# A change to a kernel

A Trainium2 kernel in Tile. Each change is traced through the code before it is run; then its result is given, and at the end why.

## The inputs

From the reference program:

~~~python
D_MODEL = 1024
BATCH = 1
SEQ = 1024
DEPTH = 2
A_HEADS = 4
A_DK = 64
A_DV = 128
B_HEADS = 4
B_DK = 128
B_DV = 128
B_CONV = 5
C_WIDTH = 512
C_CONV = 31
D_HEADS = 8
D_DH = 64
D_GROUPS = ((128, 1), (512, 4), (2048, 16))
REL_BUCKETS = 32
REL_MAX_DIST = 1024
CHUNK = 64
EPS = 1e-6
NEG = -1e30
MIX_EVEN = A_HEADS * A_DV + B_HEADS * B_DV
MIX_ODD = C_WIDTH + D_HEADS * D_DH
B_QKV = B_HEADS * (2 * B_DK + B_DV)
EVEN_SPLITS = (A_HEADS * A_DK, A_HEADS * A_DK, A_HEADS * A_DV, A_HEADS * A_DV, 4 * A_HEADS, B_QKV, 4 * B_HEADS, MIX_EVEN)
ODD_SPLITS = (C_WIDTH, C_WIDTH, D_HEADS * D_DH, D_HEADS * D_DH, D_HEADS * D_DH, MIX_ODD)
EVEN_IN = sum(EVEN_SPLITS)
ODD_IN = sum(ODD_SPLITS)
N_EVEN = (DEPTH + 1) // 2
N_ODD = DEPTH // 2
kernel_name = 'bidir_hybrid_mlstm_gdn_conformer_dilated'
_drawn_inputs = setup_inputs
def setup_inputs(seed: int = 0) -> dict:
    key = jax.random.key(seed)
    ks = jax.random.split(key, 24)
    f32 = jnp.float32
    def nrm(k, shape, sd):
        return jax.random.normal(k, shape, f32) * sd
    forget_b = jnp.linspace(3.0, 6.0, A_HEADS, dtype=f32)
    m_gate_b = jnp.concatenate([nrm(ks[6], (N_EVEN, 2, A_HEADS), 0.1), forget_b + nrm(ks[7], (N_EVEN, 2, A_HEADS), 0.1)], axis=1)
    dt = jnp.exp(jax.random.uniform(ks[8], (N_EVEN, 2, B_HEADS), f32, math.log(1e-3), math.log(1e-1)))
    dt_bias = dt + jnp.log(-jnp.expm1(-dt))
    a_log = jnp.log(jax.random.uniform(ks[9], (N_EVEN, 2, B_HEADS), f32, 1.0, 16.0))
    return {
        'x': nrm(ks[0], (BATCH, SEQ, D_MODEL), 1.0),
        'c': nrm(ks[1], (BATCH, D_MODEL), 1.0),
        'norm_g': 1.0 + nrm(ks[2], (DEPTH, D_MODEL), 0.02),
        'ada_w': nrm(ks[3], (DEPTH, D_MODEL, 3 * D_MODEL), D_MODEL ** -0.5),
        'ada_b': nrm(ks[4], (DEPTH, 3 * D_MODEL), 0.02),
        'ev_w_in': nrm(ks[5], (N_EVEN, D_MODEL, EVEN_IN), D_MODEL ** -0.5),
        'ev_m_gate_b': m_gate_b,
        'ev_dn_dt_bias': dt_bias,
        'ev_dn_a_log': a_log,
        'ev_dn_conv_w': nrm(ks[10], (N_EVEN, B_CONV, B_QKV), B_CONV ** -0.5),
        'ev_m_norm_g': 1.0 + nrm(ks[11], (N_EVEN, A_HEADS * A_DV), 0.02),
        'ev_dn_norm_g': 1.0 + nrm(ks[12], (N_EVEN, B_HEADS * B_DV), 0.02),
        'ev_w_out': nrm(ks[13], (N_EVEN, MIX_EVEN, D_MODEL), MIX_EVEN ** -0.5),
        'od_w_in': nrm(ks[14], (N_ODD, D_MODEL, ODD_IN), D_MODEL ** -0.5),
        'od_dw_w': nrm(ks[15], (N_ODD, C_CONV, C_WIDTH), C_CONV ** -0.5),
        'od_dw_b': nrm(ks[16], (N_ODD, C_WIDTH), 0.02),
        'od_ln_g': 1.0 + nrm(ks[17], (N_ODD, C_WIDTH), 0.02),
        'od_ln_b': nrm(ks[18], (N_ODD, C_WIDTH), 0.02),
        'od_w_out': nrm(ks[19], (N_ODD, MIX_ODD, D_MODEL), MIX_ODD ** -0.5),
        'rel_bias': nrm(ks[20], (REL_BUCKETS, D_HEADS), 0.5),
        'final_g': 1.0 + nrm(ks[21], (D_MODEL,), 0.02),
    }
def setup_inputs(seed=0):
    import zlib
    import numpy as np
    out = dict(_drawn_inputs(seed))
    spreads = {}
    factors = {'norm_g': 3.313,
     'ev_m_norm_g': 8.0,
     'ev_dn_norm_g': 8.0,
     'od_dw_b': 8.0,
     'od_ln_g': 8.0,
     'od_ln_b': 8.0,
     'final_g': 2.746}
    for name, (base, spread) in spreads.items():
        noise = np.random.default_rng([zlib.crc32(name.encode()), seed]).standard_normal(out[name].shape)
        drawn = base * np.exp(spread * noise) if base else spread * noise
        out[name] = jnp.asarray(drawn.astype(out[name].dtype))
    for name, factor in factors.items():
        out[name] = (out[name] * factor).astype(out[name].dtype)
    return out
~~~

## The kernel

This version passes the check below. Parts that the changes do not touch are left out, as marked.

~~~python
from contextlib import ExitStack
import numpy as np
import concourse.bass as bass
import concourse.tile as tile
from concourse import mybir
from concourse.masks import make_identity
from concourse._compat import with_exitstack
F32 = mybir.dt.float32
F32R = mybir.dt.float32r
AF = mybir.ActivationFunctionType
ALU = mybir.AluOpType
AX = mybir.AxisListType
PSUM = bass.MemoryType.PSUM
DRAM = bass.MemoryType.DRAM
P = 128
T = 1024
D = 1024
KT = 8
NCH = 8
# ... lines 20 to 28 left out
def consts():
    sel = np.zeros((P, 2), np.float32)
    for r in range(P):
        if r % 32 < 4:
            sel[r, 0] = 1.0
        elif r % 32 < 8:
            sel[r, 1] = 1.0
# ... lines 36 to 38 left out
    onehot = (t5_bucket(rel)[None, :] == np.arange(32)[:, None]).astype(np.float32)
    times = np.concatenate([(np.abs(r1) <= 64).astype(np.int64), (np.abs(r2) <= 64).astype(np.int64) + (r2 % 4 == 0)])
    seen = np.where(times == 0, 1e30, -np.log(np.maximum(times, 1).astype(np.float64))).astype(np.float32)[None, :]
    return {"sel": sel, "onehot": onehot, "seen": seen}
# ... lines 43 to 50 stand in the diff
    cst = pool("cst", 1)
    pg = pool("pg", 1)
    wk = pool("wk", 2)
    dr = pool("dr", 1, DRAM)
    psi = pool("psi", 2, PSUM)
    psw_s = ExitStack()
    psw = psw_s.enter_context(tc.tile_pool(name="psw", bufs=6, space=PSUM))
    def right(name, bufs):
        st = ExitStack()
        return st, st.enter_context(tc.tile_pool(name=name, bufs=bufs, side="right"))
    PAGES = {"h": 16, "a": 8, "k": 4, "b": 3}
    def page(name, shape=(P, T), dt=F32, tag="b"):
        return pg.tile(list(shape), dt, tag=tag, name=name, bufs=PAGES[tag])
    BANKS = {"t": 1, "A": 2, "B": 2, "C": 1}
    banks = {}
    def bank(name, shape=(P, 512), tag="t"):
        if not banks:
            return psw.tile(list(shape), F32, tag="w", name=name)
        return banks["pool"].tile(list(shape), F32, tag=tag, name=name, bufs=BANKS[tag])
    def ibank(name, shape=(P, 512)):
        return psi.tile(list(shape), F32, tag="in", name=name)
    def f(ap):
        return ap.bitcast(F32)
    def low():
        return tc.high_priority(-100000)
    def behind(ins, first):
        tc.add_manual_dep(ins, first.name, mybir.DependencyInfo(mybir.DependencyClass.NoSync, mybir.DependencyReason.DATA),
# ... lines 78 to 81 left out
    def nm(s):
        uid[0] += 1
        return f"{s}_{uid[0]}"
    def htile(name):
        return wk.tile([P, 512], F32, tag="h", name=nm(name), bufs=3)
    def half(hf):
        return slice(hf * 512, hf * 512 + 512)
    def mm(o, l, r, s, e):
        return nc.tensor.matmul(o, lhsT=l, rhs=r, start=s, stop=e).ins
# ... lines 91 to 97 left out
    def powh(dst, src, n, pos=False):
        nc.gpsimd.tensor_tensor(out=dst, in0=src, in1=expo[:, 1 if pos else 0, 0:n], op=ALU.pow)
    def tr(o, i):
        k = i.shape[0]
        nc.tensor.transpose(o, i, ident[:k, :k])
# ... lines 103 to 115 left out
    def load_ada(c0, tag):
        r = []
        for k2 in range(2):
            shape = [P, 4, 256]
            t_ = page(nm("ada"), shape, tag=tag) if tag else pst.tile(shape, F32, tag="ada", name=nm("ada"), bufs=6)
            nc.sync.dma_start(out=t_, in_=ada_w[0, k2 * 512:k2 * 512 + 512, c0:c0 + 256].rearrange("(k p) c -> p k c", p=P))
            r.append(t_)
        return r
    vec = cst.tile([P, P], F32, name="vec")
    b_ = bank("vecps")
# ... lines 126 to 128 left out
    C_C, C_NG, C_MG, C_DG, C_DWB, C_LG, C_LB, C_AB = 0, 8, 24, 28, 32, 36, 40, 44
# ... lines 130 to 135 left out
    def ada_sum(tiles, name):
        acc = htile(name)[:, 0:256]
        for k in range(KT):
            w_ = tiles[k // 4][:, k % 4, :]
# ... lines 140 to 145 left out
        ps = bank(nm("adaps"))
# ... lines 147 to 176 left out
    def wsplit(w_ap, name):
        raw = wk.tile([P, KT, P], F32, tag="wraw", name=nm("wraw"))
        hi = wk.tile([P, KT, P], F32R, tag="whi", name=nm("whi"))
        lo = wk.tile([P, KT, P], F32R, tag="wlo", name=nm("wlo"))
# ... lines 181 to 186 left out
        nc.scalar.copy(out=hi, in_=raw)
        nc.gpsimd.tensor_tensor(out=lo, in0=raw, in1=f(hi), op=ALU.subtract)
        return hi, lo
    def prod(ps, w, hT_h, ks):
        (hi, lo), (hhi, hlo) = w, hT_h
        for k in ks:
            mm(ps, hi[:, k, :], hhi[k], k == 0, False)
            mm(ps, hi[:, k, :], hlo[k], False, False)
            pace["mm"] = mm(ps, lo[:, k, :], hhi[k], False, k == KT - 1)
    def project(w, hT, name, use):
        for hf in range(2):
            ps = ibank(nm(name))
            prod(ps, w, hT[hf], range(KT))
            use(hf, ps)
    w0 = ev_w_in[0]
    def in0(c0, name, use):
        project(wsplit(w0[:, c0:c0 + P], name), hT, name, use)
    ada = [[]]
    for i in range(2):
        ada[0].append(load_ada(1024 * i, "h"))
        load_x(2 * i)
        load_x(2 * i + 1)
    wgr = pst.tile([P, KT, 32], F32, name="wgr")
    nc.sync.dma_start(out=wgr[:, :, 0:16], in_=w0[:, 1536:1552].rearrange("(k p) c -> p k c", p=P))
    nc.sync.dma_start(out=wgr[:, :, 16:32], in_=w0[:, 3088:3104].rearrange("(k p) c -> p k c", p=P))
    wghi = page("wghi", (P, KT, P), F32R)
    wglo = page("wglo", (P, KT, P), F32R)
    zg = page("zg", (P, KT, P))
    nc.gpsimd.memset(zg, 0.0)
    junk0 = page("junk0", tag="k")
    def scale_x(ti):
        r = token_rms(xts[ti], junk0)
        if ti < 4 or ti % 2:
            nc.scalar.mul(out=xts[ti], in_=xts[ti], mul=r)
        else:
            nc.vector.tensor_scalar(out=xts[ti], in0=xts[ti], scalar1=r, scalar2=None, op0=ALU.mult)
    for ti in range(4):
# ... lines 224 to 226 left out
            ada_cols(0, ada_sum(tiles, "ada"), b0)
# ... lines 228 to 231 left out
    nc.scalar.copy(out=wghi, in_=zg)
# ... lines 233 to 250 left out
    for ti in range(4, 8):
# ... lines 252 to 254 left out
    hT = [alloc_hT(0) for _ in range(2)]
# ... lines 256 to 261 left out
        for w_, ps in zip(group, gps[hf]):
# ... lines 263 to 266 left out
    for ti in range(4, 8):
# ... lines 268 to 277 left out
    b_ = bank("cwps")
# ... lines 279 to 292 left out
    ssq = cst.tile([P, NCH, 4], F32, name="ssq")
    ivr = cst.tile([P, NCH, 4], F32, name="ivr")
    def conv_in():
        xp = page(nm("xp"), (P, T + 4))
# ... lines 297 to 300 left out
        w_ = lambda j: cw[:, j * 12 + cidx:j * 12 + cidx + 1]
# ... lines 302 to 307 left out
        for hf in range(2):
            y_ = y[:, half(hf)]
            for j in range(5):
                t_ = y_ if j == 0 else htile("cv")
# ... lines 312 to 321 left out
    def turn(src, q, tag="t"):
        b_ = bank(nm("turn"), tag=tag)
# ... lines 324 to 338 left out
    right_a, pa = right("pa", 1)
    g_row = dr.tile([2, D], F32, name="g_row")
    def modulation():
        for l, c0 in ((0, 2048), (0, 2560), (1, 0), (1, 1024), (1, 512), (1, 1536), (1, 2048), (1, 2560)):
            acc = pa.tile([P, 512], F32, tag="macc", name=nm("macc"), bufs=1)
            for k in range(KT):
                t_ = pa.tile([P, 512], F32, tag="ada", name=nm("ada"), bufs=2)
# ... lines 346 to 370 left out
    for hf in range(2):
        nc.scalar.activation(out=Pg[:, half(hf)], in_=gps[hf][0], func=AF.Identity, scale=gv[:, 1:2], bias=gv[:, 5:6])
    xps = []
    for h in range(2):
        xp, use = conv_in()
        for hf in range(2):
# ... lines 377 to 383 left out
        xp, use = conv_in()
# ... lines 385 to 395 left out
        for r_, pos in zip(rst, (0, P - 1)):
# ... lines 397 to 437 left out
    def bc8(t_, r0=0):
# ... lines 439 to 448 left out
    nc.scalar.mul(out=nmu[0:8], in_=cs2[0:8], mul=-1.0)
# ... lines 450 to 468 left out
    for src, dst in ((cs1, col1), (cs2, col2)):
# ... lines 470 to 498 left out
    def dn_scales():
        nc.vector.tensor_scalar(out=ssk, in0=ssk, scalar1=4.0 * EPS, scalar2=None, op0=ALU.add)
        fl = lambda t_: t_.rearrange("p a b -> p (a b)")
# ... lines 502 to 508 left out
        nc.vector.tensor_tensor(out=ckef, in0=cc, in1=kef, op=ALU.mult)
    def decays(B_, d, ch):
        sel_mask(B_, d)
# ... lines 512 to 519 stand in the diff
        tcs = slice(ch * P, ch * P + P)
        KK = bank(nm("KK"), (P, 4, P), "B")
        for h in range(4):
            mm(KK[:, h, :], kT[h][:, tcs], kT[h][:, tcs], True, True)
        B_ = pn.tile([P, 8, P], F32, tag="N", name=nm("N"), bufs=4)
        nc.sync.dma_start(out=B_, in_=gc_d[:, tcs].rearrange("(o r) l -> o r l", o=1).to_broadcast([P, 8, P]))
        for d in range(2):
            decays(B_[:, 4 * d:4 * d + 4, :], d, ch)
            for h in range(4):
                u = 4 * d + h
# ... lines 530 to 566 stand in the diff
        in0(1552 + h * P, "dq", use)
        y = page(nm("qT"))
        conv5(xp, h, y)
        nc.sync.dma_start(out=qT_d[h], in_=y)
        for q in range(2):
            squares(turn(y, q, tags[q]), ssq, q, h)
    def dn_v(h):
        xp, use = conv_in()
        in0(2576 + h * P, "dv", use)
        y = page(nm("vT"))
        (conv5s if h in () else conv5)(xp, 8 + h, y)
        for q in range(2):
            b_ = turn(y, q)
            t_ = htile("vt")
# ... lines 581 to 587 left out
    def gate_chunk(cidx):
# ... lines 589 to 595 left out
        if cidx < 4:
            u_ = page(nm("mo"))
# ... lines 598 to 603 left out
    right_m, pm = right("pm", 1)
    right_n, pn = right("pn", 1)
    dn_scales()
    for ch in range(NCH):
        dn_system(ch)
    right_n.close()
    right_b, pb = right("pb", 1)
    NL = pb.tile([P, 64, 64], F32, name="NL")
    mq = [page(f"mq{j}", tag="a") for j in range(2)]
    mk = [page(f"mk{j}", tag="a") for j in range(2)]
    oml_d = dr.tile([NCH, P, 4, P], F32, name="oml_d")
# ... lines 615 to 617 left out
    def mlstm_weights(ch):
        tcs = slice(ch * P, ch * P + P)
        Ss = [bank(nm("S"), (P, 2, P), "A") for e in range(2)]
        for q in range(2):
            for e in range(2):
                hp = slice(e * 64, e * 64 + 64)
                mm(Ss[e][:, q, :], mk[q][hp, tcs], mq[q][hp, tcs], True, True)
        for d in range(2):
            E = etile("Em")
# ... lines 627 to 634 left out
    def mlstm_step(j):
        for d in range(2):
            ch = j if d == 0 else NCH - 1 - j
            tcs = slice(ch * P, ch * P + P)
            E = etile("E")
# ... lines 640 to 649 left out
            for q in range(2):
                for e in range(2):
                    h = 2 * q + e
                    hp = slice(e * 64, e * 64 + 64)
# ... lines 654 to 665 left out
            for h in range(4):
                o_ = om[:, h, :]
                src = pss[h % 2][:, h // 2, 0:P]
# ... lines 669 to 712 left out
        for ch in visits[0:4]:
# ... lines 714 to 718 left out
    for step, n in ((dn_q, 0), (m_q, 0), (dn_q, 1), (m_q, 1), (dn_q, 2), (m_k, 0), (dn_q, 3), (m_k, 1), (m_v, 0), (m_v, 1), (m_v, 2), (m_v, 3), (mlstm, 0), (dn_v, 0), (dn_v, 1), (dn_inverse, 0), (dn_v, 2), (dn_v, 3)):
        step(n)
    G1 = (None,None,4,6)
    for cidx, j in enumerate(G1):
# ... lines 723 to 728 stand in the diff
    right_c, pc = right("pc", 2)
    qT = []
    for h in range(4):
        qT.append(page(f"qT{h}", tag="a"))
        nc.sync.dma_start(out=qT[h], in_=qT_d[h])
    ogd = [page(f"ogd{q}", (P, 2, 4, P), tag="a") for q in range(4)]
    at_d = dr.tile([2, NCH, P, 4, P], F32, name="at_d")
    Sst = [None, None]
    seen2 = set()
    def dn_step(j):
        for d in range(2):
            ch = j if d == 0 else NCH - 1 - j
            tcs = slice(ch * P, ch * P + P)
            u8 = slice(4 * d, 4 * d + 4)
            fb, sb = slice(64 * d, 64 * d + 64), slice(64 - 64 * d, 128 - 64 * d)
            Y = pc.tile([P, 4, P], F32, tag="Y", name=nm("Y"))
# ... lines 745 to 753 stand in the diff
                mm(ps[sb, h, :], aux[fb, 1, h, :], aux[fb, 0, h, :], True, True)
            nc.scalar.copy(out=aux[sb, 0], in_=ps[sb])
            ps = bank(nm("T2"), (P, 4, 64), "C")
            for h in range(4):
                mm(ps[fb, h, :], aux[sb, 0, h, :], Y[sb, h, sb], True, True)
            nc.scalar.copy(out=Y[fb, :, sb], in_=ps[fb])
            if ch in seen2:
                B_ = etile(("E", "Em")[d])
                nc.sync.dma_start(out=B_, in_=at_d[d, ch])
            else:
                ps = bank(nm("KQ"), (P, 4, P), "t")
                for h in range(4):
                    mm(ps[:, h, :], kT[h][:, tcs], qT[h][:, tcs], True, True)
                Bs = {}
                for d_ in (d, 1 - d):
                    B_ = Bs[d_] = etile(("E", "Em")[d_])
# ... lines 770 to 772 left out
                B_ = Bs[d]
# ... lines 774 to 789 left out
            if j < NCH - 1:
                ke = pc.tile([P, 4, P], F32, tag="ke", name=nm("ke"), bufs=3)
                nc.sync.dma_start(out=ke, in_=kt_d[tcs])
                v2 = pc.tile([P, 4, P], F32, tag="v2", name=nm("v2"))
# ... lines 794 to 824 left out
    def load_wout(w, gate, tags="h" * 16):
        his, los = [], []
        for k in range(KT):
# ... lines 828 to 830 left out
            hi = page(nm("wohi"), dt=F32R, tag=tags[2 * k])
# ... lines 832 to 838 left out
        hi = wk.tile([P, KT, P], F32R, tag="whi", name=nm("mhi"))
        lo = wk.tile([P, KT, P], F32R, tag="wlo", name=nm("mlo"))
        nc.scalar.copy(out=hi[:, 0:n], in_=m)
# ... lines 842 to 845 left out
        for hf in range(2):
# ... lines 847 to 858 left out
    def mix0(ti, early=False):
# ... lines 860 to 863 left out
        src = [om, ogd[ti // 2][:, ti % 2]]
        for h in range(8):
            nc.scalar.activation(out=junk, in_=src[h // 4][:, h % 4, :], func=AF.Square, scale=128.0 ** -0.5,
                                 accum_out=ss[:, 0, h:h + 1])
# ... lines 868 to 883 left out
    x1_d = dr.tile([T, D], F32, name="x1_d")
# ... lines 885 to 887 left out
    def out0(ti, pool_, after):
# ... lines 889 to 893 left out
        def use(hf, ps):
            s_ = half(hf)
# ... lines 896 to 908 left out
    def half1(hf):
        r = []
        for ti in range(4 * hf, 4 * hf + 4):
# ... lines 912 to 916 left out
            r.append(kept[ti])
# ... lines 918 to 920 left out
    for cidx, j in zip(range(len(G1), 8), (None,None,None,3)):
        with ExitStack() if j is None else tc.issue_after(marks[j]):
            last_gate = gate_chunk(cidx)
    with tc.issue_after(last_gate):
        g0 = pc.tile([P, D], F32, name="g0", bufs=1)
        nc.sync.dma_start(out=g0, in_=g_row[0:1].to_broadcast([P, D]))
        mixed.append(mix0(3, True))
        wo = load_wout(ev_w_out[0], g0)
# ... lines 929 to 934 stand in the diff
    for ti, after in ((1, (0, 5)), (0, (6,))):
        out0(ti, pd, after)
    hT1[0] = alloc_hT(1, ("a", "k"))
    half1(0)
    for ti, after in ((5, (7,)), (6, ()), (7, ())):
# ... lines 940 to 942 left out
    hT = hT1
    oh = page("oh", (P, N1 + N23))
    nc.sync.dma_start(out=oh[0:32], in_=onehot)
    sn = page("sn", (P, N1 + N23))
    nc.sync.dma_start(out=sn[0:8], in_=seen.to_broadcast([8, N1 + N23]))
    rb = pd.tile([32, 8], F32, name="rb", bufs=1)
    nc.sync.dma_start(out=rb, in_=rel_bias)
    for a0, n in ((0, N1), (N1, N23)):
        b_ = bank(nm("rbps"))
        mm(b_[0:8, 0:n], rb, oh[0:32, a0:a0 + n], True, True)
        nc.vector.scalar_tensor_tensor(out=sn[0:8, a0:a0 + n], in0=b_[0:8, 0:n], scalar=-1.0, in1=sn[0:8, a0:a0 + n],
                                       op0=ALU.mult, op1=ALU.add)
    nb_d = dr.tile([8, N1 + N23], F32, name="nb_d")
    nc.sync.dma_start(out=nb_d, in_=sn[0:8])
    z_d = dr.tile([2, 8, P * 513], F32, name="z_d")
    for g, (a0, n) in enumerate(((0, N1), (N1, N23))):
# ... lines 959 to 964 stand in the diff
        project(wsplit(w1[:, c0:c0 + P], name), hT, name, use)
    right_e, pe = right("pe", 2)
    cw1 = pe.tile([P, 124], F32, tag="cw1", name="cw1", bufs=1)
    st = pe.tile([P, P], F32, tag="bias", name="cw1st", bufs=1)
    nc.sync.dma_start(out=st[0:124], in_=od_dw_w[0].rearrange("j (r p) -> (j r) p", p=P))
    b_ = bank("cw1ps")
    tr(b_[:, 0:124], st[0:124])
    nc.vector.tensor_scalar(out=cw1, in0=b_[:, 0:124], scalar1=0.5, scalar2=None, op0=ALU.mult)
    lnv = wk.tile([P, 4, 4], F32, tag="lnv", name="lnv", bufs=1)
    for i, (col, sc) in enumerate(((C_LG, 0.5), (C_LB, 0.5), (C_LG, 0.25), (C_LB, 0.25))):
        nc.vector.tensor_scalar(out=lnv[:, i, :], in0=vec[:, col:col + 4], scalar1=sc, scalar2=None, op0=ALU.mult)
    ones = pe.tile([P, P], F32, name="ones", bufs=1)
    nc.vector.memset(ones, 1.0 / 512.0)
    epsc = cst.tile([P, 1], F32, name="epsc")
# ... lines 979 to 987 stand in the diff
            prod(ps, wb, hT[hf], range(KT))
# ... lines 989 to 1005 stand in the diff
            s_ = half(hf)
            sm = htile("sm")
            nc.gpsimd.tensor_tensor(out=sm, in0=us[0][:, s_], in1=us[1][:, s_], op=ALU.add)
            for i in range(2, 4):
                nc.gpsimd.tensor_tensor(out=sm, in0=sm, in1=us[i][:, s_], op=ALU.add)
            sms.append(sm)
        yield
        for hf in range(2):
            s_ = half(hf)
            b_ = ibank(nm("mean"))
            mm(b_, ones, sms[hf], True, True)
            for i in range(4):
                nc.vector.tensor_tensor(out=us[i][:, s_], in0=us[i][:, s_], in1=b_, op=ALU.subtract)
        for hf in range(2):
            s_ = half(hf)
            sq = [htile("sq") for i in range(2)]
            for i in range(4):
                nc.scalar.activation(out=sq[min(i, 1)], in_=us[i][:, s_], func=AF.Square)
                if i:
                    nc.gpsimd.tensor_tensor(out=sq[0], in0=sq[0], in1=sq[1], op=ALU.add)
            yield
            v_ = ibank(nm("var"))
            mm(v_, ones, sq[0], True, True)
            rs = htile("rstd")
            nc.scalar.activation(out=rs, in_=v_, func=AF.Ln, bias=epsc)
            nc.scalar.activation(out=rs, in_=rs, func=AF.Exp, scale=-0.5)
            for i in range(4):
                u_ = us[i][:, s_]
                nc.vector.tensor_tensor(out=u_, in0=u_, in1=rs, op=ALU.mult)
                th = htile("th")
                nc.scalar.activation(out=th, in_=u_, func=AF.Tanh, scale=lnv[:, 0, i:i + 1], bias=lnv[:, 1, i:i + 1])
                nc.scalar.activation(out=u_, in_=u_, func=AF.Identity, scale=lnv[:, 2, i:i + 1], bias=lnv[:, 3, i:i + 1])
# ... lines 1038 to 1053 stand in the diff
        nc.scalar.copy(out=v1[0:64, 0:9:8, :], in_=b_[0:64, 0:2, :])
        for j0, n in ((1, 4), (5, 3)):
            b_ = ibank(nm("vps"), (P, 4, P))
            for j in range(n):
                o_ = 64 + (j0 + j - 1) * P
                tr(b_[:, j, :], vT_[:, o_:o_ + P])
            nc.scalar.copy(out=v1[:, j0:j0 + n, :], in_=b_[:, 0:n, :])
        for q in range(2):
            b_ = ibank(nm("vps"), (P, 4, P))
            for j in range(4):
# ... lines 1064 to 1100 stand in the diff
                    ks[0] = 64
                    tr(tb[0:64, 0, :], pt[:, 64:128])
                    tr(tb[:, 1, :], pt[:, 128:256])
                elif i == 7:
                    ks[1] = 64
                    tr(tb[:, 0, :], pt[:, 0:128])
                    tr(tb[0:64, 1, :], pt[:, 128:192])
                else:
                    tr(tb[:, 0, :], pt[:, 0:128])
                    tr(tb[:, 1, :], pt[:, 128:256])
                tr(tb[:, 2, :], pt[:, 256:384])
                tr(tb[:, 3, :], pt[:, 384:512])
# ... lines 1113 to 1116 left out
                    nc.vector.tensor_copy(out=PT[:, 2:4, :], in_=tb[:, 2:4, :])
                else:
                    nc.vector.tensor_copy(out=PT, in_=tb)
                for k, g, k_, v_ in ((0, 0, ks[0], v1[0:ks[0], i, hp]), (1, 0, ks[1], v1[0:ks[1], i + 1, hp]),
# ... lines 1121 to 1143 stand in the diff
            nc.vector.scalar_tensor_tensor(out=w[:, g], in0=w[:, g], scalar=0.5, in1=mlo, op0=ALU.mult, op1=ALU.mult)
# ... lines 1145 to 1158 stand in the diff
    zt_d = dr.tile([8, P, T], F32, name="zt_d")
    def zgate(j):
        g_ = page(nm("zt"))
        def use(hf, ps):
            gh = g_[:, half(hf)]
            nc.scalar.activation(out=gh, in_=ps, func=AF.Tanh, scale=0.5)
            nc.vector.scalar_tensor_tensor(out=gh, in0=gh, scalar=1.0, in1=ps, op0=ALU.add, op1=ALU.mult)
        in1(2560 + j * P, "z1", use)
        nc.sync.dma_start(out=zt_d[j], in_=g_)
    def gated(j, src):
        g_ = page(nm("zr"))
# ... lines 1170 to 1204 stand in the diff
    accs = {}
    def rows1(ti):
        return slice(ti * P, ti * P + P)
    def load_acc(ti):
        accs[ti] = page(nm("acc"), tag="a")
        nc.sync.dma_start(out=accs[ti], in_=x1_d[rows1(ti), :])
# ... lines 1211 to 1214 left out
    def add_out(ti, ms, k0):
        his, los = wo
        for hf in range(2):
            ps = ibank(nm("y"))
            s_ = half(hf)
# ... lines 1220 to 1228 left out
    for ti in range(EARLY):
# ... lines 1230 to 1233 left out
    for hf in range(2):
        s_ = half(hf)
        nc.vector.tensor_tensor(out=m7[:, s_], in0=m7[:, s_], in1=oT[:, s_], op=ALU.mult)
        nc.scalar.copy(out=m7hi[:, s_], in_=m7[:, s_])
        nc.vector.tensor_tensor(out=m7lo[:, s_], in0=m7[:, s_], in1=f(m7hi[:, s_]), op=ALU.subtract)
    for ti in range(EARLY):
# ... lines 1240 to 1243 left out
    def finish(ti):
        a_ = accs[ti]
# ... lines 1246 to 1248 left out
    for ti in range(EARLY):
# ... lines 1250 to 1260 left out
def kernel(**inputs):
# ... lines 1262 to 1267 left out
    for name in _INS + _CONSTS:
        a = given[name]
        arrays[f"in_{name}_dram"] = a
        args.append(nc.dram_tensor(f"in_{name}_dram", a.shape, mybir.dt.from_np(a.dtype), kind="ExternalInput").ap())
    for i, (shape, dtype) in enumerate(_OUTS):
        dt = mybir.dt.from_np(np.dtype(dtype))
        args.append(nc.dram_tensor(f"out_{i}_dram", shape, dt, kind="ExternalOutput").ap())
# ... lines 1275 to 1278 left out
~~~

## The check

Each version is built for the chip and then run in the instruction-level simulator with its race detector on. The run must end, and the outputs must be finite and agree with the reference within bounds. A version can fail by a data race, a semaphore race, a deadlock, NaN or inf, wrong values, a read of memory that it has not written, or a refusal by the build. The simulator fills memory that was never written with NaN and refuses most reads of bytes that still belong to an earlier tile. Tile gives a tile its slot at its first write; tiles of one tag take their slots in the order in which the code first writes them, while other ready work may be reordered; a deadlock over slots is found when the kernel is built. The race detector takes semaphore waits and drains, with what follows from them, as order. Queue order serves between TensorE's matmuls and transposes, except in the row-tile case below; on another engine it does not order a compute instruction's write after an earlier compute instruction's read, whatever the distance. It also counts as data races, when nothing orders them, two engines on one PSUM bank and 32-partition quadrant, reads included; two matmuls from different row tiles of one tiling mode into one bank and quadrant; and two Pool instructions in which different Q7 cores both read or both write the same 16 partitions, the cores being counted from each operand's start partition. A wait on an engine's compute instruction covers its earlier compute instructions. Most reads of SBUF or PSUM bytes last written under another tensor's name are refused, padding included.

## Change 1, to the kernel above

~~~diff
--- before.py
+++ after.py
@@ -43,8 +43,9 @@
 @with_exitstack
 def trunk(ctx, tc, x, c, norm_g, ada_w, ada_b, ev_w_in, ev_m_gate_b, ev_dn_dt_bias, ev_dn_a_log,
           ev_dn_conv_w, ev_m_norm_g, ev_dn_norm_g, ev_w_out, od_w_in, od_dw_w, od_dw_b, od_ln_g,
-          od_ln_b, od_w_out, rel_bias, final_g, sel, onehot, seen, out):
+          od_ln_b, od_w_out, rel_bias, final_g, sel, onehot, seen, out, dbg=None, upto=99):
     nc = tc.nc
+    dbg = dbg or {}
     def pool(name, bufs, space=None):
         kw = {"space": space} if space is not None else {}
         return ctx.enter_context(tc.tile_pool(name=name, bufs=bufs, **kw))
@@ -512,8 +513,8 @@
         for h in range(4):
             nc.scalar.activation(out=B_[:, h, :], in_=B_[:, h, :], func=AF.Exp, bias=ngc[:, ch, 4 * d + h:4 * d + h + 1])
     nd_d = dr.tile([2, NCH, 4, P, P], F32, name="nd_d")
-    xi_d = dr.tile([2, 2, NCH, 4, 64, 64], F32, name="xi_d")
-    xt_d = dr.tile([2, 2, NCH, 4, 64, 64], F32, name="xt_d")
+    nt_d = dr.tile([NCH, 4, P, P], F32, name="nt_d")
+    xl_d = [dr.tile([2, 2, NCH, 4, 64, 64], F32, name=f"xl{i}_d") for i in range(2)]
     def etile(tag):
         return wk.tile([P, 4, P], F32, tag=tag, name=nm("E"), bufs=2)
     def dn_system(ch):
@@ -530,37 +531,36 @@
                 nc.vector.scalar_tensor_tensor(out=B_[:, u, :], in0=KK[:, h, :], scalar=ncc[:, ch, u:u + 1],
                                                in1=B_[:, u, :], op0=ALU.mult, op1=ALU.mult)
             nc.sync.dma_start(out=nd_d[d, ch].rearrange("h j i -> j h i"), in_=B_[:, 4 * d:4 * d + 4, :])
+        ps = bank(nm("NT"), (P, 4, P), "A")
+        for h in range(4):
+            tr(ps[:, h, :], B_[:, 4 + h, :])
+        Nt = pn.tile([P, 4, P], F32, tag="NT", name=nm("Nt"), bufs=2)
+        nc.scalar.copy(out=Nt, in_=ps)
+        nc.sync.dma_start(out=nt_d[ch].rearrange("h i j -> i h j"), in_=Nt)
     def dn_inverse(n):
-        iv = lambda shape: pb.tile(shape, F32, tag="iv", name=nm("iv"), bufs=1)
-        lane = lambda t_, d: t_[d].rearrange("b c h j i -> (b c h) (j i)")
-        blk = lambda d, b, j0, n: nd_d[d, :, :, 64 * b + j0:64 * b + j0 + n, 64 * b:64 * b + 64].rearrange("c h j i -> (c h) j i")
-        for b in range(2):
-            nc.sync.dma_start(out=NL[32 * b:32 * b + 32], in_=blk(0, b, 0, 64))
+        iv = lambda shape: pb.tile(shape, F32, tag="iv", name=nm("iv"), bufs=2)
+        for d, src in enumerate((nd_d[0], nt_d)):
+            for b in range(2):
+                bs = slice(64 * b, 64 * b + 64)
+                nc.sync.dma_start(out=NL[64 * d + 32 * b:64 * d + 32 * b + 32],
+                                  in_=src[:, :, bs, bs].rearrange("c h j i -> (c h) j i"))
         flat = NL.rearrange("p a b -> p (a b)")
-        for q in range(4):
-            r_ = iv([P, 16, 64])
-            for b in range(2):
-                nc.sync.dma_start(out=r_[64 + 32 * b:96 + 32 * b], in_=blk(1, b, 16 * q, 16))
-            nc.scalar.copy(out=flat[64:128, (3 - q) * 1024:(4 - q) * 1024], in_=r_.rearrange("p a b -> p (a b)")[64:128, ::-1])
         for k in range(62, 0, -1):
             m = 63 - k
-            t_ = iv([P, k, m])
-            nc.vector.tensor_tensor(out=t_, in0=NL[:, 0:k, k:k + 1].to_broadcast([P, k, m]),
-                                    in1=NL[:, k:k + 1, k + 1:64].to_broadcast([P, k, m]), op=ALU.mult)
-            nc.vector.tensor_tensor(out=NL[:, 0:k, k + 1:64], in0=NL[:, 0:k, k + 1:64], in1=t_, op=ALU.add)
+            halves = [(0, k)] if k * m <= 512 else [(0, k // 2), (k // 2, k)]
+            ts = [iv([P, b_ - a_, m]) for a_, b_ in halves]
+            for t_, (a_, b_) in zip(ts, halves):
+                nc.vector.tensor_tensor(out=t_, in0=NL[:, a_:b_, k:k + 1].to_broadcast([P, b_ - a_, m]),
+                                        in1=NL[:, k:k + 1, k + 1:64].to_broadcast([P, b_ - a_, m]), op=ALU.mult)
+            for t_, (a_, b_) in zip(ts, halves):
+                nc.vector.tensor_tensor(out=NL[:, a_:b_, k + 1:64], in0=NL[:, a_:b_, k + 1:64], in1=t_, op=ALU.add)
         nc.vector.memset(flat[:, 0:4096:65], 1.0)
-        nc.sync.dma_start(out=lane(xi_d, 0), in_=flat[0:64])
-        for q in range(4):
-            r_ = iv([P, T])
-            nc.scalar.copy(out=r_[64:128], in_=flat[64:128, (3 - q) * 1024:(4 - q) * 1024][:, ::-1])
-            nc.sync.dma_start(out=lane(xi_d, 1)[:, q * 1024:(q + 1) * 1024], in_=r_[64:128])
-        for q in range(4):
-            r_ = iv([P, 16, 64])
-            nc.scalar.copy(out=r_[0:64], in_=NL[0:64, :, q * 16:q * 16 + 16].rearrange("p a b -> p b a"))
-            nc.scalar.copy(out=r_[64:128], in_=NL[64:128, ::-1, 48 - q * 16:64 - q * 16][:, :, ::-1].rearrange("p a b -> p b a"))
-            for d in range(2):
-                nc.sync.dma_start(out=lane(xt_d, d)[:, q * 1024:(q + 1) * 1024],
-                                  in_=r_[64 * d:64 * d + 64].rearrange("p a b -> p (a b)"))
+        lane = lambda t_: t_.rearrange("d b c h j i -> (d b c h) (j i)")
+        nc.sync.dma_start(out=lane(xl_d[0]), in_=flat)
+        for q in range(8):
+            r_ = iv([P, 8, 64])
+            nc.scalar.copy(out=r_, in_=NL[:, :, q * 8:q * 8 + 8].rearrange("p a b -> p b a"))
+            nc.sync.dma_start(out=lane(xl_d[1])[:, q * 512:(q + 1) * 512], in_=r_.rearrange("p a b -> p (a b)"))
     qT_d = dr.tile([4, P, T], F32, name="qT_d")
     def dn_q(h, tags="tB"):
         xp, use = conv_in()
@@ -723,6 +723,13 @@
         with ExitStack() if j is None else tc.issue_after(mmarks[j]):
             gate_chunk(cidx)
     assert next(pace["gen"], None) is None and pace.get("done")
+    if upto == 3:
+        for q in range(8):
+            nc.sync.dma_start(out=dbg["oml"][:, q * 4:(q + 1) * 4, :], in_=oml_d[q])
+        right_b.close()
+        right_m.close()
+        right_a.close()
+        return
     right_b.close()
     right_m.close()
     right_a.close()
@@ -745,9 +752,9 @@
             nc.gpsimd.memset(Y[sb, :, fb], 0.0)
             for b in range(2):
                 bs = slice(b * 64, b * 64 + 64)
-                nc.sync.dma_start(out=Y[bs, :, bs], in_=xi_d[d, b, ch].rearrange("h j i -> j h i"))
+                nc.sync.dma_start(out=Y[bs, :, bs], in_=xl_d[d][d, b, ch].rearrange("h j i -> j h i"))
             aux = pc.tile([P, 2, 4, 64], F32, tag="aux", name=nm("aux"))
-            nc.sync.dma_start(out=aux[fb, 0], in_=xt_d[d, d, ch].rearrange("h j i -> j h i"))
+            nc.sync.dma_start(out=aux[fb, 0], in_=xl_d[1 - d][d, d, ch].rearrange("h j i -> j h i"))
             nc.sync.dma_start(out=aux[fb, 1], in_=nd_d[d, ch, :, fb, sb].rearrange("h j i -> j h i"))
             ps = bank(nm("T1"), (P, 4, 64), "C")
             for h in range(4):
@@ -929,6 +936,12 @@
         for ti, after in ((3, (4,)), (4, (2,)), (2, (1,))):
             out0(ti, None, after)
     fold(1, 0, 8)
+    if upto == 4:
+        for q in range(4):
+            nc.sync.dma_start(out=dbg["ogd"][:, q * 8:(q + 1) * 8, :], in_=ogd[q].rearrange("p a b c -> p (a b) c"))
+        nc.sync.dma_start(out=dbg["ssq"], in_=ssq.rearrange("p a b -> p (a b)"))
+        right_c.close()
+        return
     right_c.close()
     right_d, pd = right("pd", 2)
     hT1 = [None, None]
@@ -959,6 +972,18 @@
         for h in range(8):
             nc.sync.dma_start(out=z_d[g, h].rearrange("(q l) -> q l", l=513)[:, 0:n],
                               in_=nb_d[h:h + 1, a0:a0 + n].to_broadcast([P, n]))
+    if upto == 5:
+        for ti in range(8):
+            t_ = page(nm("dbg"))
+            nc.sync.dma_start(out=t_, in_=x1_d[ti * P:(ti + 1) * P, :])
+            nc.sync.dma_start(out=dbg["x1"][ti * P:(ti + 1) * P, :], in_=t_)
+        for k in range(8):
+            t_ = page(nm("dbg"))
+            for hf in range(2):
+                nc.vector.tensor_tensor(out=t_[:, hf * 512:hf * 512 + 512], in0=f(hT[hf][0][k]), in1=f(hT[hf][1][k]), op=ALU.add)
+            nc.sync.dma_start(out=dbg["h1"][k * P:(k + 1) * P, :], in_=t_)
+        right_d.close()
+        return
     right_d.close()
     w1 = od_w_in[0]
     def in1(c0, name, use):
@@ -979,9 +1004,7 @@
     nc.vector.memset(epsc, EPS)
     def glu(cidx):
         u_ = page(nm("gbt"))
-        xp = page(nm("xp31"), (P, T + 30), tag="h")
-        nc.gpsimd.memset(xp[:, 0:15], 0.0)
-        nc.gpsimd.memset(xp[:, T + 15:T + 30], 0.0)
+        xp = page(nm("xp31"), tag="h")
         wb, wa = [wsplit(w1[:, c0 + cidx * P:c0 + cidx * P + P], "g") for c0 in (512, 0)]
         for hf in range(2):
             ps = ibank(nm("gb"))
@@ -989,17 +1012,35 @@
             nc.scalar.activation(out=u_[:, half(hf)], in_=ps, func=AF.Tanh, scale=0.5)
             ps = ibank(nm("ga"))
             prod(ps, wa, hT[hf], range(KT))
-            nc.vector.scalar_tensor_tensor(out=xp[:, 15 + hf * 512:527 + hf * 512], in0=u_[:, half(hf)], scalar=1.0, in1=ps,
+            nc.vector.scalar_tensor_tensor(out=xp[:, half(hf)], in0=u_[:, half(hf)], scalar=1.0, in1=ps,
                                            op0=ALU.add, op1=ALU.mult)
         return xp
+    us = [page(nm("u"), tag="h") for j in range(4)]
+    def taps(cidx):
+        for j in [15] + [j for j in range(31) if j != 15]:
+            yield j - 15, cw1[:, j * 4 + cidx:j * 4 + cidx + 1]
+    def conv31s(cidx, xp):
+        y = us[cidx]
+        for t0 in (0, 512):
+            for d, w_ in taps(cidx):
+                lo, hi = max(t0, -d), min(t0 + 512, T - d)
+                if d == 0:
+                    nc.scalar.activation(out=y[:, lo:hi], in_=xp[:, lo:hi], func=AF.Identity, scale=w_,
+                                         bias=vec[:, C_DWB + cidx:C_DWB + cidx + 1])
+                else:
+                    t_ = htile("cv")[:, 0:hi - lo]
+                    nc.scalar.mul(out=t_, in_=xp[:, lo + d:hi + d], mul=w_)
+                    nc.gpsimd.tensor_tensor(out=y[:, lo:hi], in0=y[:, lo:hi], in1=t_, op=ALU.add)
     def conv31(cidx, xp):
         y = us[cidx]
-        w_ = lambda j: cw1[:, j * 4 + cidx:j * 4 + cidx + 1]
-        nc.vector.tensor_scalar(out=y, in0=xp[:, 0:T], scalar1=w_(0), scalar2=vec[:, C_DWB + cidx:C_DWB + cidx + 1],
-                          op0=ALU.mult, op1=ALU.add)
-        for j in range(1, 31):
-            nc.vector.scalar_tensor_tensor(out=y, in0=xp[:, j:j + T], scalar=w_(j), in1=y, op0=ALU.mult, op1=ALU.add)
-        return y
+        for d, w_ in taps(cidx):
+            lo, hi = max(0, -d), min(T, T - d)
+            if d == 0:
+                nc.vector.tensor_scalar(out=y, in0=xp, scalar1=w_, scalar2=vec[:, C_DWB + cidx:C_DWB + cidx + 1],
+                                        op0=ALU.mult, op1=ALU.add)
+            else:
+                nc.vector.scalar_tensor_tensor(out=y[:, lo:hi], in0=xp[:, lo + d:hi + d], scalar=w_, in1=y[:, lo:hi],
+                                               op0=ALU.mult, op1=ALU.add)
     def layer_norm():
         sms = []
         for hf in range(2):
@@ -1038,16 +1079,33 @@
                 nc.vector.scalar_tensor_tensor(out=u_, in0=th, scalar=1.0, in1=u_, op0=ALU.add, op1=ALU.mult)
         for j in range(4):
             gated(j, us[j])
-    od_d = [dr.tile([T, 132], F32, name=f"od_d{p_}") for p_ in range(4)]
+    od_d = [dr.tile([2, T, 132], F32, name=f"od_d{p_}") for p_ in range(4)]
     r4 = lambda t_: t_.rearrange("p (n r) -> p r n", r=4)
     def qkv(p_):
-        tag = ("a", "h")[p_ % 2]
-        qT_, kT_, vT_ = page(nm("aq"), tag=tag), page(nm("ak"), tag=tag), page(nm("av"))
-        in1(1024 + p_ * P, "aq", lambda hf, ps: nc.scalar.mul(out=qT_[:, half(hf)], in_=ps, mul=-0.125))
-        in1(1536 + p_ * P, "ak", lambda hf, ps: nc.scalar.copy(out=kT_[:, half(hf)], in_=ps))
+        tag = "aaha"[p_]
+        Q = [page(nm("aq"), dt=F32R, tag=tag) for e in range(2)]
+        K = [page(nm("ak"), dt=F32R, tag=tag) for e in range(2)]
+        KL, vT_ = page(nm("akl"), dt=F32R, tag="h"), page(nm("av"))
+        own = [slice(64 * e, 64 * e + 64) for e in range(2)]
+        def use_q(hf, ps):
+            s_ = half(hf)
+            for e in range(2):
+                hp, op = own[e], own[1 - e]
+                nc.scalar.mul(out=Q[e][hp, s_], in_=ps[hp], mul=-0.125)
+                nc.vector.scalar_tensor_tensor(out=Q[e][op, s_], in0=ps[hp], scalar=-0.125, in1=f(Q[e][hp, s_]),
+                                               op0=ALU.mult, op1=ALU.subtract)
+        def use_k(hf, ps):
+            s_ = half(hf)
+            for e in range(2):
+                hp, op = own[e], own[1 - e]
+                nc.scalar.copy(out=K[e][hp, s_], in_=ps[hp])
+                nc.vector.tensor_tensor(out=KL[hp, s_], in0=ps[hp], in1=f(K[e][hp, s_]), op=ALU.subtract)
+                nc.gpsimd.tensor_copy(out=K[e][op, s_], in_=f(K[e][hp, s_]))
+        in1(1024 + p_ * P, "aq", use_q)
+        in1(1536 + p_ * P, "ak", use_k)
         in1(2048 + p_ * P, "av", lambda hf, ps: nc.scalar.copy(out=vT_[:, half(hf)], in_=ps))
         v1 = pe.tile([P, 9, P], F32, tag="v1", name=nm("v1"))
-        v2 = page(nm("v2"), (P, 8, P), tag=tag)
+        v2 = page(nm("v2"), (P, 8, P), tag="h")
         b_ = ibank(nm("vps"), (P, 4, P))
         tr(b_[0:64, 0, :], vT_[:, 0:64])
         tr(b_[0:64, 1, :], vT_[:, 960:1024])
@@ -1064,37 +1122,39 @@
                 i = q * 4 + j
                 tr(b_[:, j, :], r4(vT_)[:, i // 2, (i % 2) * P:(i % 2) * P + P])
             nc.scalar.copy(out=v2[:, q * 4:q * 4 + 4, :], in_=b_)
-        return qT_, kT_, v1, v2
+        return Q, K, KL, v1, v2
     def attention(p_, t_in):
-        qT_, kT_, v1, v2 = t_in
+        Q, K, KL, v1, v2 = t_in
         bias = pe.tile([P, 2, 640], F32, tag="bias", name=nm("bias"), bufs=1)
         for e in range(2):
             for g, (b0, n) in enumerate(((0, 256), (256, 384))):
                 nc.sync.dma_start(out=bias[:, e, b0:b0 + n],
                                   in_=z_d[g, 2 * p_ + e, 0:P * 512].rearrange("(q l) -> q l", l=512)[:, 127:127 + n])
-        o1 = page(nm("o1"), (P, 8, P), tag=("a", "h")[p_ % 2])
-        st1 = wk.tile([P, 8, 4], F32, tag="st1", name=nm("st1"))
         for i in range(8):
             c0, c1 = (64, 256) if i == 0 else (0, 192) if i == 7 else (0, 256)
             hb = i % 2
             ob = bank(nm("ob"), (P, 2, 2, 64), "tC"[hb])
-            o2 = wk.tile([P, 132], F32, tag="o2", name=nm("o2"))
+            o2 = wk.tile([P, 2, 132], F32, tag="o2", name=nm("o2"))
             for e in range(2):
                 hp = slice(64 * e, 64 * e + 64)
                 ps = bank(nm("sc"), tag="A")
-                mm(ps[:, c0:c1], qT_[hp, i * P:i * P + P], kT_[hp, i * P - 64 + c0:i * P - 64 + c1], True, True)
-                mm(ps[:, 256:512], r4(qT_)[hp, i // 2, hb * P:hb * P + P], r4(kT_)[hp, i // 2, :], True, True)
+                q1, k1 = slice(i * P, i * P + P), slice(i * P - 64 + c0, i * P - 64 + c1)
+                q2 = slice(hb * P, hb * P + P)
+                mm(ps[:, c0:c1], Q[e][:, q1], K[e][:, k1], True, False)
+                mm(ps[:, c0:c1], Q[e][hp, q1], KL[hp, k1], False, True)
+                mm(ps[:, 256:512], r4(Q[e])[:, i // 2, q2], r4(K[e])[:, i // 2, :], True, False)
+                mm(ps[:, 256:512], r4(Q[e])[hp, i // 2, q2], r4(KL)[hp, i // 2, :], False, True)
                 pt = wk.tile([P, 512], F32, tag=("E", "Em")[e], name=nm("pt"), bufs=2)
                 PT = pe.tile([P, 4, P], F32, tag="PT", name=nm("PT"), bufs=4)
-                mn1, mn2 = st1[:, i, 2 + e:3 + e], o2[:, 130 + e:131 + e]
+                mn1, mn2 = o2[:, 0, 130 + e:131 + e], o2[:, 1, 130 + e:131 + e]
                 x1_, x2_ = pt[:, c0:c1], pt[:, 256:512]
                 g0_ = 256 + (1 - hb) * P
                 nc.vector.tensor_tensor_reduce(out=x1_, in0=ps[:, c0:c1], in1=bias[:, e, c0:c1], scale=1.0, scalar=1e30,
                                                op0=ALU.add, op1=ALU.min, accum_out=mn1)
                 nc.vector.tensor_tensor_reduce(out=x2_, in0=ps[:, 256:512], in1=bias[:, e, g0_:g0_ + 256], scale=1.0,
                                                scalar=1e30, op0=ALU.add, op1=ALU.min, accum_out=mn2)
-                nc.scalar.activation(out=x1_, in_=x1_, func=AF.Exp, scale=-1.0, bias=mn1, accum_out=st1[:, i, e:e + 1])
-                nc.scalar.activation(out=x2_, in_=x2_, func=AF.Exp, scale=-1.0, bias=mn2, accum_out=o2[:, 128 + e:129 + e])
+                nc.scalar.activation(out=x1_, in_=x1_, func=AF.Exp, scale=-1.0, bias=mn1, accum_out=o2[:, 0, 128 + e:129 + e])
+                nc.scalar.activation(out=x2_, in_=x2_, func=AF.Exp, scale=-1.0, bias=mn2, accum_out=o2[:, 1, 128 + e:129 + e])
                 tb = bank(nm("pT"), (P, 4, P), "B")
                 ks = [P, P]
                 if i == 0:
@@ -1121,23 +1181,23 @@
                                      (2, 1, P, v2[:, i - hb, hp]), (3, 1, P, v2[:, i - hb + 1, hp])):
                     for c in (0, 64):
                         mm(ob[c:c + 64, g, e, :], PT[0:k_, k, c:c + 64], v_, k % 2 == 0, k % 2 == 1)
-            nc.scalar.copy(out=o1[:, i, :], in_=ob[:, 0].rearrange("p e d -> p (e d)"))
-            nc.scalar.copy(out=o2[:, 0:P], in_=ob[:, 1].rearrange("p e d -> p (e d)"))
-            nc.sync.dma_start(out=od_d[p_].rearrange("(h q r) d -> h r q d", h=2, r=4)[hb, i // 2], in_=o2)
+            nc.scalar.copy(out=o2[:, :, 0:P], in_=ob.rearrange("p g e d -> p g (e d)"))
+            nc.sync.dma_start(out=od_d[p_][0, i * P:i * P + P], in_=o2[:, 0])
+            nc.sync.dma_start(out=od_d[p_][1].rearrange("(h q r) d -> h r q d", h=2, r=4)[hb, i // 2], in_=o2[:, 1])
             yield
-        n2 = pe.tile([P, 8, 132], F32, tag="n2", name=nm("n2"), bufs=1)
-        nc.sync.dma_start(out=n2, in_=od_d[p_].rearrange("(i q) d -> q i d", q=P))
-        yield o1, st1, n2
-    def combine(o1, st1, n2, tags, bank_):
+        n12 = pe.tile([P, 2, 8, 132], F32, tag="n2", name=nm("n12"), bufs=1)
+        nc.sync.dma_start(out=n12, in_=od_d[p_].rearrange("g (i q) d -> q g i d", q=P))
+        yield n12
+    def combine(n12, tags, bank_):
         w = wk.tile([P, 2, 8, 2], F32, tag="cw_", name=nm("w"), bufs=1)
         dn = wk.tile([P, 2, 8, 2], F32, tag="cd_", name=nm("dn"), bufs=1)
         mlo = wk.tile([P, 8, 2], F32, tag="cm_", name=nm("mlo"), bufs=1)
-        nc.vector.tensor_tensor(out=mlo, in0=st1[:, :, 2:4], in1=n2[:, :, 130:132], op=ALU.min)
-        nc.vector.tensor_tensor(out=w[:, 0], in0=mlo, in1=st1[:, :, 2:4], op=ALU.subtract)
-        nc.vector.tensor_tensor(out=w[:, 1], in0=mlo, in1=n2[:, :, 130:132], op=ALU.subtract)
+        o1, n2 = n12[:, 0], n12[:, 1]
+        nc.vector.tensor_tensor(out=mlo, in0=o1[:, :, 130:132], in1=n2[:, :, 130:132], op=ALU.min)
+        for g in range(2):
+            nc.vector.tensor_tensor(out=w[:, g], in0=mlo, in1=n12[:, g, :, 130:132], op=ALU.subtract)
         nc.scalar.activation(out=w, in_=w, func=AF.Exp)
-        nc.vector.tensor_tensor(out=dn[:, 0], in0=w[:, 0], in1=st1[:, :, 0:2], op=ALU.mult)
-        nc.vector.tensor_tensor(out=dn[:, 1], in0=w[:, 1], in1=n2[:, :, 128:130], op=ALU.mult)
+        nc.vector.tensor_tensor(out=dn, in0=w, in1=n12[:, :, :, 128:130], op=ALU.mult)
         nc.vector.tensor_tensor(out=mlo, in0=dn[:, 0], in1=dn[:, 1], op=ALU.add)
         nc.vector.reciprocal(out=mlo, in_=mlo)
         for g in range(2):
@@ -1145,14 +1205,14 @@
         wb = lambda g: w[:, g].rearrange("p i (e o) -> p i e o", o=1).to_broadcast([P, 8, 2, 64])
         v4 = lambda t_: t_.rearrange("p i (e d) -> p i e d", e=2)
         nc.gpsimd.tensor_tensor(out=v4(n2[:, :, 0:P]), in0=v4(n2[:, :, 0:P]), in1=wb(1), op=ALU.mult)
-        nc.gpsimd.tensor_tensor(out=v4(o1), in0=v4(o1), in1=wb(0), op=ALU.mult)
-        nc.gpsimd.tensor_tensor(out=o1, in0=o1, in1=n2[:, :, 0:P], op=ALU.add)
+        nc.gpsimd.tensor_tensor(out=v4(o1[:, :, 0:P]), in0=v4(o1[:, :, 0:P]), in1=wb(0), op=ALU.mult)
+        nc.gpsimd.tensor_tensor(out=o1[:, :, 0:P], in0=o1[:, :, 0:P], in1=n2[:, :, 0:P], op=ALU.add)
         yield
         oT = page(nm("oT"), tag=tags)
         for q in range(2):
             b_ = bank_(nm("oTps"), (P, 4, P))
             for j in range(4):
-                tr(b_[:, j, :], o1[:, q * 4 + j, :])
+                tr(b_[:, j, :], o1[:, q * 4 + j, 0:P])
             nc.scalar.copy(out=oT[:, half(q)], in_=b_.rearrange("p a b -> p (a b)"))
         yield oT
     mix1_d = dr.tile([8, P, T], F32, name="mix1_d")
@@ -1170,35 +1230,40 @@
         nc.sync.dma_start(out=g_, in_=zt_d[j])
         nc.gpsimd.tensor_tensor(out=g_, in0=g_, in1=src, op=ALU.mult)
         nc.sync.dma_start(out=mix1_d[j], in_=g_)
-    xps = [glu(cidx) for cidx in range(4)]
-    us = [page(nm("u"), tag="h") for cidx in range(4)]
+    xps = [None] * 4
+    xps[0] = glu(0)
+    conv31s(0, xps[0])
+    xps[1] = glu(1)
+    conv31(1, xps[1])
+    xps[2] = glu(2)
+    conv31(2, xps[2])
+    xps[3] = glu(3)
     ins = qkv(0)
-    for cidx in range(2):
-        conv31(cidx, xps[cidx])
+    conv31(3, xps[3])
     parts = None
-    fill = [(4, 0, 1), (5, 2, 3), (6, 7), ()]
+    fill = [(0,1,2,3),(4,5),(6,7),()]
     for p_ in range(4):
         steps = attention(p_, ins)
-        comb = combine(*parts, "b", ibank) if p_ else None
-        norm = layer_norm() if p_ == 2 else iter(())
+        comb = combine(parts, "b", ibank) if p_ else None
         for i, parts in enumerate(steps):
-            if i in (1, 3, 5, 6):
-                next(norm, None)
             if comb and i == 2:
                 next(comb)
             if comb and i == 4:
                 gated(3 + p_, next(comb))
         if p_ == 0:
-            for j in (2, 3):
-                conv31(j, xps[j])
-        for j in fill[p_]:
-            zgate(j)
+            for j in fill[p_]:
+                zgate(j)
+            for _ in layer_norm():
+                pass
+        else:
+            for j in fill[p_]:
+                zgate(j)
         if p_ < 3:
             ins = qkv(p_ + 1)
-    g1 = pe.tile([P, D], F32, name="g1", bufs=1)
+    g1 = page("g1", tag="h")
     nc.sync.dma_start(out=g1, in_=g_row[1:2].to_broadcast([P, D]))
     wo = load_wout(od_w_out[0], g1, "kkkk" + "h" * 12)
-    comb = combine(*parts, "a", lambda name, shape: bank(name, shape, "B"))
+    comb = combine(parts, "a", lambda name, shape: bank(name, shape, "B"))
     next(comb)
     m7 = page("m7", tag="a")
     nc.sync.dma_start(out=m7, in_=zt_d[7])
~~~

### Trace

1. The diff, hunk by hunk.
 - `trunk` gains `dbg=None, upto=99`; the `upto == 3/4/5` blocks are new early returns.
 - `xi_d`/`xt_d` become `nt_d` and two `xl_d` tiles.
 - `dn_system` adds a bank of tag "A", a `pn` tile of tag "NT" and a store to `nt_d`.
 - `dn_inverse` is rewritten on `NL`, with `iv` at 2 buffers of at most 512 elements.
 - `dn_step` reads `xl_d[d]` and `xl_d[1 - d]`.
 - `glu` drops the padding of `xp`; `conv31s` is new and `conv31` now clips its ranges.
 - `qkv` makes F32R tiles `Q[2]`, `K[2]` and `KL` under tags "aaha" and "h".
 - `attention` accumulates two matmuls per score region; `o2` becomes [P, 2, 132]; `od_d` gains a leading 2.
 - `combine` takes `n12`. The driver reorders glu, conv, layer norm and zgate, with a new `fill`. `g1` moves to page tag "h".

2. Debug blocks. `upto` defaults to 99, so `upto == 3`, `4` and `5` are all false and none of the three blocks is traced. Nothing changes there.

3. `dn_inverse` input. Lane 64d+32b+4c+h receives `src[:, :, bs, bs]`, which is [8, 4, 64, 64] merged to 32 lanes. For d=1 the source is `nt_d`, written in `dn_system` from `tr(ps[:, h, :], B_[:, 4 + h, :])`. Units 4 to 7 of `B_` belong to d=1, and their masking is finished before the transpose. All eight chunks are stored before `dn_inverse` runs.

4. Elimination. At k=62, m=1, the product is 62 and there is one half. At k=31, m=32, the product is 992: halves (0,15) and (15,31), with 480 and 512 elements. At k=1, m=62, there is one half. Does splitting let an update feed a later product? Both products are formed before the adds. Column k and row k also lie outside `NL[:, a_:b_, k + 1:64]` with rows below k. The split is equivalent.

5. Outputs of the inverse. `xl_d[0]` holds X for d=0 and its transpose for d=1, and `xl_d[1]` the opposite, from `rearrange("p a b -> p b a")`. `Y` reads `xl_d[d][d, b, ch]`, which is X in each direction. `aux` reads `xl_d[1 - d]`, the transpose. Eight stores of 512 columns cover all 4096. The names and regions match.

6. Convolution. For d=15 and t0=512, hi = min(1024, 1009) = 1009 and the source ends at 1024. For d=-15 and t0=0, lo = 15 and the source starts at 0. Tap d=0 is yielded first and writes the full range before any accumulation. `y` is therefore fully written, and `xp` is read only in 0:1024, which `glu` writes in two halves.

7. `qkv` operands. `Q[e][op]` takes -0.125*ps minus the rounded high part; both inputs start at `hp`, one in PSUM and one in SBUF, so the second-PSUM-input hazard is absent. `K[e][op]` is copied by Pool from SBUF. Could Pool cores 0-3 writing partitions 64-127 clash with an older Pool writer of that slot using cores 4-7? The first writer of each K tile is ScalarE (`nc.scalar.copy(out=K[e][hp, s_]`), which waits for the old tile's release, and the Pool copy reads that result. Semaphores order the two.

8. Scores. The 128-row product gives qhi*khi + qlo*khi, and the 64-row product on `hp` adds qhi*klo. Flags are True/False then False/True. The Trainium skill's PSUM page says a `first_mm` clears bits over the whole bank. The second region's start comes only after the first region is complete, and its data survives. One bank sees only the 64-row tile of one e; the other e has its own bank of tag "A".

9. Slots. The allocation of `hT1[1]` is left out, so the "h" total cannot be formed exactly. If the halves take 4 "a", 4 "k" and 8 "h", eight "h" remain. The order xp0, us0, xp1, us1, xp2, us2, xp3, KL fills them. v2 and us3 take slots that come free, such as xp0's after `conv31s(0)` and xp1's after `conv31(1)`; both releases depend on earlier work. At p_=2, Q, K, KL and v2 take 6 beside KL and v2 of p_=1, making 8. No cycle appears in the printed lines.

10. `n12`. Both groups of `od_d[p_]` are stored for i = 0..7. In `o2`, columns 0:128 come from `ob`, 128:130 from the Exp accumulators and 130:132 from the minima, so all 132 are written. `combine` gets one tile, and its shapes agree at [P, 2, 8, 2]. The `pe` pool grows by 4224 B for `n12` and loses 4096 B for `g1`.

11. Driver and `zt_d`. Who writes `zt_d[j]` before `gated(j, ...)` reads it? At p_=0, `fill[0]` is (0,1,2,3): `zgate` stores zt_d[0..3], then `layer_norm` ends with `gated(j, us[j])` for j = 0..3. Those reads are covered.

12. At p_=1, `comb` exists. At i == 4 the loop runs `gated(3 + p_, next(comb))`, which is `gated(4, oT)`. Inside it is `nc.sync.dma_start(out=g_, in_=zt_d[j])` with j=4. The store of zt_d[4] comes from `zgate(4)`, and 4 is now in `fill[1]` = (4,5), traced in the `else` branch after the attention loop of p_=1. Could another line write zt_d[4] earlier? `zt_d` is written only by `zgate`; the old `fill[0]` was (4, 0, 1), which supplied it. The new list does not.

13. Could scheduling rescue it? The read is traced first, so the later store is a write after that read and must wait for it. The read always sees unwritten DRAM. At p_=2, `gated(5)` follows `fill[1]`; at p_=3, `gated(6)` follows `fill[2]`; m7 reads zt_d[7] after `fill[2]`. Only j=4 fails.

14. Consequence. By the code's order, `g_` is filled with the unwritten bytes, multiplied by `src` and stored in mix1_d[4], which feeds the output projection.

15. Weighing. The inverse, the convolution and the split scores hold up in the printed lines. The read of zt_d[4] before `zgate(4)` is certain on every schedule. The forecast is a read of never-written memory; NaN in the output would be its downstream form.

Verdict before the run: it reads memory that it has not written, or goes out of bounds (chance of passing: 3 in 100).

### Result

The version produced NaN or inf.

~~~text
NonfiniteError: zt_d_7270 has 131072 nan elements, 100%
~~~

## Trying a fix

Step 12 found it. The 131072 nan elements of zt_d_7270, 100% of what is read, match one P by T slice, 128 * 1024: zt_d[4], fetched by `gated(3 + p_, next(comb))` at p_ = 1. Moving 4 into `fill[0]` stores it first and keeps the new order.

~~~diff
--- before.py
+++ after.py
@@ -1242,5 +1242,5 @@
     conv31(3, xps[3])
     parts = None
-    fill = [(0,1,2,3),(4,5),(6,7),()]
+    fill = [(0,1,2,3,4),(5,),(6,7),()]
     for p_ in range(4):
         steps = attention(p_, ins)
~~~

All of zt_d[0..4] is now stored before the attention loop of p_ = 1; 5, 6 and 7 already precede their reads. `zgate(4)` takes one of the three "b" pages and frees it after its store, so no new tile is held and no slot cycle should appear. The failed run got past the build. The remaining risk is a second fault in the combine, the output projection or the numerics of the split scores. Chance of passing: 86 in 100.

The patched version passed the check.

The run confirms the cause and the patch: with 4 in `fill[0]` the check passes, so no second fault was hidden behind the read. The patch cures the fault: the store of `zt_d[4]` is now traced before its read, which waits for it. It gives up the change's place for `zgate(4)`, which now runs before `layer_norm` at `p_` = 0 and no longer beside `zgate(5)`. The patched version was not run on a chip.

## Why change 1 failed

The rule that decides comes from the code and the checker: a DRAM slab has to be written, in program order, before the line that reads it, and unwritten memory is filled with NaN. Before the change, `fill = [(4, 0, 1), (5, 2, 3), (6, 7), ()]` protected these lines, because 4 stood in the group run at `p_` = 0.

A chip would be harmed too (not run): by the code's order it would multiply whatever HBM held there into `mix1_d[4]`.

The trace in hindsight. The cause was reached. Step 12 decided it: "4 is now in `fill[1]` = (4,5), traced in the `else` branch after the attention loop". Step 13 rightly leaves j = 4 as the only read that comes before its store.

One expectation missed the form of the report. Step 15 forecast a read of never-written memory, with "NaN in the output" as its downstream form. The message reports NaN, but at `zt_d`, the slab being read, and not first at an output.

Step 9 rested on the left-out allocation of `hT1[1]` ("cannot be formed exactly"). The failing run got past the build, so no slot cycle was found there. The patched version passed with no slot cycle, no race and no value outside the bounds.

To carry over. When a change regroups a list of indices that schedules producers between consumers, such as `fill`, check for each index that its writer is traced before the line that reads it.
